# A change to a kernel

A Trainium2 kernel in raw Bass. Each change is traced through the code before it is run; then its result is given, and at the end why.

## The inputs

From the reference program:

~~~python
D_MODEL = 1024
BATCH = 1
SEQ = 256
DEPTH = 1
DEC_BATCH = 8
DEC_SEQ = 1
PAST_LEN = 1024
PAGE_SIZE = 128
N_HEADS = 16
N_KV_HEADS = 2
HEAD_DIM = 64
GROUP = N_HEADS // N_KV_HEADS
WINDOW = 128
ATTN_W = N_HEADS * HEAD_DIM
KV_W = N_KV_HEADS * HEAD_DIM
D_RNN = 1280
N_RNN_BLOCKS = 10
RNN_BLOCK = D_RNN // N_RNN_BLOCKS
CONV_W = 4
LRU_C = 8.0
N_EXPERTS = 32
TOP_K = 4
D_FF = 1024
SWIGLU_LIMIT = 7.0
SWIGLU_ALPHA = 1.702
MOE_BLOCK = 128
LN_EPS = 1e-5
DEEPNORM_ALPHA = (2 * DEPTH) ** 0.25
DEEPNORM_BETA = (8 * DEPTH) ** -0.25
PROJ_SPLITS = [ATTN_W, KV_W, KV_W, D_RNN, D_RNN, D_MODEL, D_MODEL]
PROJ_W = sum(PROJ_SPLITS)
kernel_name = "hybrid_swa_rglru_moe_deepnorm_step"
~~~

The reference program's inputs, by name, type and shape:

~~~text
x_prompt: float32 [1, 256, 1024]
x_sample: float32 [8, 1, 1024]
cache_k: float32 [1, 8, 128, 2, 64]
cache_v: float32 [1, 8, 128, 2, 64]
state_conv: float32 [1, 8, 3, 1280]
state_h: float32 [1, 8, 1280]
w_in: float32 [1, 1024, 5888]
attn_sinks: float32 [1, 16]
conv_w: float32 [1, 4, 1280]
conv_b: float32 [1, 1280]
rg_wa: float32 [1, 10, 128, 128]
rg_ba: float32 [1, 1280]
rg_wx: float32 [1, 10, 128, 128]
rg_bx: float32 [1, 1280]
rg_lambda: float32 [1, 1280]
w_attn_out: float32 [1, 1024, 1024]
w_rnn_out: float32 [1, 1280, 1024]
w_out: float32 [1, 1024, 1024]
ln1_g: float32 [1, 1024]
ln1_b: float32 [1, 1024]
w_router: float32 [1, 1024, 32]
b_router: float32 [1, 32]
w_up: float32 [1, 32, 1024, 2048]
b_up: float32 [1, 32, 2048]
w_down: float32 [1, 32, 1024, 1024]
b_down: float32 [1, 32, 1024]
ln2_g: float32 [1, 1024]
ln2_b: float32 [1, 1024]
~~~

## The kernel

This version passes the check below. Parts that the changes do not touch are left out, as marked.

~~~python
from contextlib import ExitStack
import numpy as np
import concourse.bass as bass
from concourse import mybir
F32 = mybir.dt.float32
F32R = mybir.dt.float32r
I32 = mybir.dt.int32
ALU = mybir.AluOpType
ACT = mybir.ActivationFunctionType
AX = mybir.AxisListType
P = 128
D = 1024
SEQ, DECB = 256, 8
T = SEQ + DECB
KD = D // P
TILES = [(0, 128), (128, 128), (256, 8)]
# ... lines 17 to 23 left out
NE, TOPK, DFF = 32, 4, 1024
FT = 2 * DFF // P
# ... lines 26 to 32 left out
MAXOVER = 16
NB = NE + MAXOVER
NCOL = NB + 2
BIG = 4096.0
INVALID = 1e30
RING = 6
SLOT = 2048
SPLITS = 4
UPC = 8
NG = 4
# ... lines 43 to 47 left out
C_OV = C_SLOPE + 1
C_EIDX = C_OV + MAXOVER
C_W = C_EIDX + 1
# ... lines 51 to 94 left out
    for n, (name, idx, _, _) in enumerate(tiles):
# ... lines 96 to 108 left out
def build(nc, a):
    chunks, tiles, order, NPC = plan()
    NCH = len(chunks)
    CH_AO, CH_RO, CH_OUT, CH_LN, CH_BUP = NPC, NPC + 4, NPC + 12, NPC + 16, NPC + 17
    NT1 = len(tiles)
    N_GATES = max(n for n in range(NT1) if tiles[n][0] == "i") + 1
    def flat(name):
        ap = a[name]
        return ap[0]
    with ExitStack() as whole:
        def sb(name, shape, dt=F32, scope=whole):
            return scope.enter_context(nc.sbuf_tensor(name, shape, dt))
        def sem(name):
            return whole.enter_context(nc.semaphore(name))
        bank = [whole.enter_context(nc.psum_tensor(f"bank{i}", [P, 512], F32)) for i in range(8)]
        const = sb("const", [P, C_W])
        ident = const[:, C_ID:C_ID + P]
        stack = const[:, C_STACK:C_STACK + CAP]
# ... lines 127 to 133 stand in the diff
        bup = sb("bup", [P, FT, NB])
        tablei = sb("tablei", [1, NB + 2], I32)
        ones = sb("ones", [P, P])
        stats = sb("stats", [P, 3, 12])
        mv = sb("mv", [P, 3, 2])
        sd = sb("sd", [P, 3])
        rstd = sb("rstd", [P, 3])
        warm = sb("warm", [P, 1])
        epsc = sb("epsc", [P, 1])
        early = ExitStack()
        xT = sb("xT", [P, KD, T], scope=early)
# ... lines 145 to 192 left out
        rt = rgf[:, 0:768].rearrange("p (i t e) -> p i t e", i=8, t=3)
        lgt = rgf[:, 768:864].rearrange("p (t e) -> p t e", t=3)
        m8 = rgf[:, 864:888].rearrange("p (t e) -> p t e", t=3)
        rsm = rgf[:, 888:900].rearrange("p (i t) -> p i t", i=4)
        posmT = rgf[0:NE, 900:900 + T]
        ov = rgf[0:NE, 1164:1172]
        selm = rgf[0:NE, 1172:1172 + NB]
# ... lines 200 to 204 left out
        hi = sb("hi", [P, SPLITS, SLOT], F32R, scope=late)
        lo = sb("lo", [P, SPLITS, SLOT], F32R, scope=late)
# ... lines 207 to 209 left out
        xh = sb("xh", [P, 3, D], F32R, scope=late)
        xl = sb("xl", [P, 3, D], F32R, scope=late)
# ... lines 212 to 219 left out
        yT = sb("yT", [P, KD, T], scope=late)
# ... lines 221 to 230 left out
        loaded = [sem(f"loaded{i}") for i in range(RING)]
# ... lines 232 to 289 left out
        top_ready = sem("top_ready")
        exp_ready = sem("exp_ready")
        mask_ready = sem("mask_ready")
        count_done = sem("count_done")
        over_ready = sem("over_ready")
        start_done = sem("start_done")
        route_ready = sem("route_ready")
        route_turned = sem("route_turned")
# ... lines 298 to 303 stand in the diff
        gated_ready = sem("gated_ready")
        gathered = sem("gathered")
        gx_ready = sem("gx_ready")
        gx_turned = sem("gx_turned")
        gated_turned = sem("gated_turned")
        gt_ready = sem("gt_ready")
        xh_ready = sem("xh_ready")
        xl_ready = sem("xl_ready")
        xg_ready = sem("xg_ready")
        split_free = sem("split_free")
        hi_ready = sem("hi_ready")
        lo_ready = sem("lo_ready")
# ... lines 316 to 323 left out
        y_ready = sem("y_ready")
        combined = sem("combined")
        added = sem("added")
        y_cleared = sem("y_cleared")
# ... lines 328 to 334 stand in the diff
        def loads(c):
            return sum(2 if chunks[x][0] == "ln1" else 1 for x in range(c % RING, min(c + 1, NCH), RING)) \
                + sum(2 if (x - NCH) % 12 < UPC else 1 for x in range(NCH, c + 1) if x % RING == c % RING)
        def chunk_ready(e, c):
            e.wait_ge(loaded[c % RING], 16 * loads(c))
        def low_ready(e, i, b):
            if i in ON_POOL:
                e.wait_ge(lo_pool_ready, b * len(ON_POOL) + (ON_POOL.index(i) + 1))
            else:
                e.wait_ge(lo_ready, b * len(ON_DVE) + (ON_DVE.index(i) + 1))
# ... lines 345 to 347 left out
        LOADED0 = [16 * loads(NCH + i) for i in range(12)]
        PER_BLOCK = [16 * (loads(NCH + i + 12) - loads(NCH + i)) for i in range(12)]
        block = whole.enter_context(nc.Block())
        @block.sync
        def _(sp):
            win = flat("w_in").rearrange("(k p) n -> p k n", p=P)
            wao = flat("w_attn_out").rearrange("(k p) n -> p k n", p=P)
            wro = flat("w_rnn_out").rearrange("(k p) n -> p k n", p=P)
            wout = flat("w_out").rearrange("(k p) n -> p k n", p=P)
            w_up = a["w_up"].rearrange("l e d (h j n) -> (l e d) h j n", h=2, j=NG)
            w_down = a["w_down"].rearrange("l e d n -> (l e d) n")
            def used(c):
                if c < NPC:
                    sp.wait_ge(tile_done, max(n for n in range(NT1) if tiles[n][2] == c) + 1)
                elif c < CH_RO:
                    sp.wait_ge(out_done, 2 * (c - CH_AO) + 2)
                elif c < CH_OUT:
                    sp.wait_ge(out_done, 8 + c - CH_RO + 1)
                elif c < CH_LN:
                    sp.wait_ge(mix_done, 3)
# ... lines 368 to 374 stand in the diff
            sp.dma_start(xtok[0:DECB, 2, :], a["x_sample"][:, 0, :]).then_inc(s_x, 16)
            for c, (kind, at0) in enumerate(chunks):
                if c >= RING:
                    used(c - RING)
                if kind == "win":
                    pieces = [(slot(c).rearrange("p (k n) -> p k n", k=KD), win[:, :, at0:at0 + 256])]
                elif kind in ("wa", "wx"):
                    pieces = [(slot(c)[:, 0:DR].rearrange("p (n d) -> p n d", n=RT),
                               flat("rg_" + kind).rearrange("n c d -> c n d"))]
                elif kind == "wao":
                    pieces = [(slot(c).rearrange("p (k n) -> p k n", k=KD), wao[:, :, at0:at0 + 256])]
                elif kind == "wro":
                    pieces = [(slot(c)[:, 0:DR].rearrange("p (k n) -> p k n", k=RT), wro[:, :, at0:at0 + P])]
                elif kind == "wout":
                    pieces = [(slot(c).rearrange("p (k n) -> p k n", k=2), wout[:, at0:at0 + 2, :])]
                elif kind == "ln1":
                    pieces = [(slot(c)[:, 0:D], a["ln1_g"].partition_broadcast(P)),
                              (slot(c)[:, D:2 * D], a["ln1_b"].partition_broadcast(P))]
                else:
                    pieces = [(slot(c)[0:NE, :], flat("b_up"))]
                for dst, src in pieces:
                    sp.dma_start(dst, src).then_inc(loaded[c % RING], 16)
            def moe_chunk(i, row0):
                c = NCH + i
                if i < UPC:
                    j, half = i // 2, i % 2
                    for h in range(2):
                        src = w_up[bass.ds(row0 + half * 512, 512), h, j, :].rearrange("(k p) n -> p k n", p=P)
                        dst = slot(c).rearrange("p (k h n) -> p k h n", k=4, h=2)[:, :, h, :]
                        sp.dma_start(dst, src).then_inc(loaded[c % RING], 16)
                    return
                src = w_down[bass.ds(row0 + (i - UPC) * 256, 256), :].rearrange("(k p) n -> p k n", p=P)
                dst = slot(c).rearrange("p (k n) -> p k n", k=2)
                sp.dma_start(dst, src).then_inc(loaded[c % RING], 16)
            for i in range(12):
                if i < RING:
                    used(NCH + i - RING)
                else:
                    low_ready(sp, i - RING, 0)
                moe_chunk(i, 0)
            sp.wait_ge(table_ready, 1)
            blocks = sp.value_load(tablei[0:1, NB:NB + 1], min_val=NE, max_val=NB)
            with sp.Fori(1, blocks) as b:
                e = sp.value_load(tablei[0:1, bass.ds(b, 1)], min_val=0, max_val=NE - 1)
                row0 = e * D
                before = b - 1
                for i in range(12):
                    if i < RING:
                        low_ready(sp, 12 + i - RING, before)
# ... lines 424 to 433 stand in the diff
                sp.dma_start(dst, xtok[0:n, t, :]).then_inc(y_out, 16)
            sp.wait_ge(y_out, 48)
        @block.gpsimd
        def _(pool):
# ... lines 438 to 456 left out
            blocks = pool.value_load(tablei[0:1, NB:NB + 1], min_val=NE, max_val=NB)
            with pool.Fori(0, blocks) as b:
                for i in ON_POOL:
                    pool.wait_ge(hi_ready, b * 12 + (i + 1))
                    pool.tensor_tensor(lo[:, i % SPLITS, :], slot(NCH + i), hi[:, i % SPLITS, :].bitcast(F32),
                                       ALU.subtract).then_inc(lo_pool_ready, 1)
        @block.scalar
        def _(act):
# ... lines 465 to 473 left out
            act.dma_start(sink[:, :], a["attn_sinks"].partition_broadcast(P)).then_inc(s_misc, 16)
# ... lines 475 to 479 left out
            act.dma_start(wr[:, :, :], flat("w_router").rearrange("(k p) e -> p k e", p=P)).then_inc(s_bd, 16)
            act.dma_start(brb[:, :], a["b_router"].partition_broadcast(P)).then_inc(s_bd, 16)
            def turned_x(g, frm, ready, done):
                act.wait_ge(ready, g + 1)
                if g < 4:
                    t, d0 = g // 2, 4 * (g % 2)
                    act.activation(xT[:, d0:d0 + 4, t * P:(t + 1) * P],
                                   bank[frm][:, :].rearrange("p (d n) -> p d n", d=4), ACT.Copy).then_inc(done, 1)
                else:
                    act.activation(xT[:, :, SEQ:T], bank[frm][:, 0:64].rearrange("p (d n) -> p d n", d=KD),
                                   ACT.Copy).then_inc(done, 1)
            for g in range(5):
                turned_x(g, g, x_turned, xT_ready)
            def exps(h):
                act.wait_ge(max_ready, h + 1)
                for blk in range(2):
                    last = act.activation(lg[:, h % 2, blk, :], lg[:, h % 2, blk, :], ACT.Exp,
                                          bias=negm[:, blk, h:h + 1], accum_out=rsum[:, blk, h:h + 1])
                last.then_inc(probs_ready, 1)
            for what, n in order:
                if what == "tile":
                    name, idx, _, _ = tiles[n]
# ... lines 502 to 510 left out
                    elif name in ("r", "i"):
# ... lines 512 to 514 left out
                        ins = act.activation((rg if name == "r" else ig)[:, idx, :], ps, ACT.Identity,
                                             bias=par[:, col:col + 1])
# ... lines 517 to 519 left out
                elif what == "kvturn":
                    act.wait_ge(lam_in, 1)
                    act.activation(lamt[:, 2, :], lamt[:, 1, :], ACT.Exp, scale=-1.0).then_inc(lam_exp, 1)
# ... lines 523 to 525 left out
                    act.activation(ktok[:, :], bank[6][:, 256:384], ACT.Copy).then_inc(kv_ready, 1)
                    act.activation(kv8[:, :, :], bank[7][0:DECB, 0:256].rearrange("p (b n) -> p b n", b=2), ACT.Copy)\
                        .then_inc(kv_ready, 1)
                elif what == "step":
                    h = n - 1
                    if 0 <= h < NH:
# ... lines 532 to 534 left out
                        act.activation(pT[:, h % 2, :], bank[6][:, 0:384], ACT.Copy).then_inc(pT_ready, 1)
                    h = n - 2
                    if 0 <= h < NH:
                        act.wait_ge(pv_done, h + 1)
                        act.activation(otok[:, :, h * HD:(h + 1) * HD],
                                       bank[7][:, (h % 4) * P:(h % 4 + 1) * P].rearrange("p (b n) -> p b n", b=2),
                                       ACT.Copy).then_inc(o_ready, 1)
                    if n < NH:
                        exps(n)
                    if n == NH + 1:
                        act.wait_ge(den_in, 1)
                        act.activation(esk[:, :, :], esk[:, :, :], ACT.Exp).then_inc(sinkexp, 1)
                elif what == "parturn":
                    pass
                elif what == "gate" and n == 0:
                    act.wait_ge(tile_evac, N_GATES)
                    act.activation(rg[:, :, :], rg[:, :, :], ACT.Sigmoid).then_inc(gates_done, 1)
# ... lines 552 to 557 left out
                    act.activation(ig[:, :, :], ig[:, :, :], ACT.Sigmoid).then_inc(gates_done, 1)
# ... lines 559 to 575 left out
                else:
                    if n == 0:
                        for j in range(2):
                            act.wait_ge(s_kt, j + 1)
                            act.activation(kcT[:, 4 * j:4 * j + 4, :],
                                           bank[4 + j][:, :].rearrange("p (b n) -> p b n", b=4), ACT.Copy)\
                                .then_inc(s_kte, 1)
                    elif n == 1:
                        act.wait_ge(s_sm, 1)
                        act.activation(slog, slog, ACT.Exp).then_inc(s_ex, 1)
                        act.activation(srow[:, 1, :], srow[:, 1, :], ACT.Exp).then_inc(s_ex, 1)
                    elif n == 2:
                        act.wait_ge(s_ptt, 1)
                        act.activation(pTs, bank[4][:, 0:P].rearrange("p (b h) -> p b h", b=DECB), ACT.Copy)\
                            .then_inc(s_pte, 1)
            act.wait_ge(tile_evac, NT1)
            act.activation(ga[:, :, :], ga[:, :, :], ACT.Sigmoid).then_inc(gates_done, 1)
            act.activation(gb[:, :, :], gb[:, :, :], ACT.Sigmoid).then_inc(gates_done, 1)
            for g, (c0, w) in enumerate(((0, 512), (512, 512), (1024, 256))):
                act.wait_ge(pack_turned, g + 1)
                act.activation(rows[:, c0:c0 + w], bank[5 + g][0:20, 0:w], ACT.Copy).then_inc(rows_ready, 1)
            def root(t, ready, done):
# ... lines 598 to 612 stand in the diff
                act.wait_ge(gathered, count)
                for h in range(2):
                    ins = act.activation(gx[:, h * 512:(h + 1) * 512], bank[6 + h][:, :], ACT.Copy)
                ins.then_inc(gx_ready, 1)
            def take_turned(count):
                act.wait_ge(gx_turned, count)
                for h in range(2):
                    ins = act.activation(xg[:, 4 * h:4 * h + 4, :],
                                         bank[6 + h][:, :].rearrange("p (d n) -> p d n", d=4), ACT.Copy)
                ins.then_inc(xg_ready, 1)
            def take_gt(count):
                act.wait_ge(gated_turned, count)
                act.activation(gt[:, :], bank[7][:, 0:T], ACT.Copy).then_inc(gt_ready, 1)
            def take_y(before):
                act.wait_ge(split_free, before * 12 + SPLITS)
                for j in range(2):
                    act.activation(ysb[:, j * 512:(j + 1) * 512], bank[4 + j][:, :], ACT.Copy).then_inc(y_ready, 1)
# ... lines 630 to 640 stand in the diff
                        act.wait_ge(hT_done, b * NG + (j - 1))
                    act.activation(hsb[:, j % 2, :], bank[j % 2][:, :], ACT.Copy).then_inc(up_taken, 1)
                def sigmoid(j):
# ... lines 644 to 673 stand in the diff
            for t in range(3):
                root(t, var2_ready, sd2_ready)
        @block.tensor
        def _(pe):
            pe.wait_ge(s_const, 16)
            pe.wait_ge(s_x, 48)
            def turn_x(g, to, done):
                if g < 4:
                    t, d0 = g // 2, 4 * (g % 2)
                    for j in range(4):
                        last = pe.transpose(bank[to][:, j * P:(j + 1) * P], xtok[:, t, (d0 + j) * P:(d0 + j + 1) * P],
                                            ident)
                else:
                    for d in range(KD):
                        last = pe.transpose(bank[to][:, d * 8:d * 8 + 8], xtok[0:DECB, 2, d * P:(d + 1) * P],
# ... lines 689 to 724 left out
            for what, n in order:
                if what == "tile":
                    name, idx, c, half = tiles[n]
# ... lines 728 to 805 left out
            for m in range(16):
# ... lines 807 to 810 left out
                if m < 8:
                    c, half = CH_AO + m // 2, m % 2
                    w, src, kk = slot(c).rearrange("p (k n) -> p k n", k=KD), oT, KD
                else:
                    c, half = CH_RO + m - 8, 0
# ... lines 816 to 831 left out
            def mix_tile(t, k0, k1):
                t0, n = TILES[t]
                for k in range(k0, k1):
                    chunk_ready(pe, CH_OUT + k // 2)
                    w = slot(CH_OUT + k // 2).rearrange("p (k n) -> p k n", k=2)
                    for h in range(2):
                        last = pe.matmul(mix[t][h][0:n, :], ga[:, k, t0:t0 + n],
                                         w[:, k % 2, h * 512:(h + 1) * 512], start=k == 0, stop=k == KD - 1)
                if k1 == KD:
                    last.then_inc(mix_done, 1)
            def logits(t):
                t0, n = TILES[t]
                pe.wait_ge(x1T_ready, (2, 4, 5)[t])
                for k in range(KD):
                    last = pe.matmul(bank[LOGITS[t]][0:n, 0:NE], xT[:, k, t0:t0 + n], wr[:, k, :],
                                     start=k == 0, stop=k == KD - 1)
                last.then_inc(logits_done, 1)
            mix_tile(0, 0, KD)
            mix_tile(1, 0, KD)
            pe.wait_ge(x1_ready, 1)
            turn_x(0, TURN_TO[0], x1_turned)
            turn_x(1, TURN_TO[1], x1_turned)
            mix_tile(2, 0, KD // 2)
            pe.wait_ge(s_bd, 32)
            logits(0)
# ... lines 857 to 867 stand in the diff
                for u in range(t):
                    pe.matmul(bank[6][0:n, t * NE:(t + 1) * NE], ones[:, 0:n], mask(u, P), start=u == 0, stop=False)
                pe.matmul(bank[6][0:n, t * NE:(t + 1) * NE], const[0:n, C_TRI:C_TRI + n], mask(t, n),
                          start=t == 0, stop=True)
            for t, (t0, n) in enumerate(TILES):
# ... lines 873 to 875 left out
            pe.matmul(bank[7][0:NE, 8:9], const[0:NE, C_TRI:C_TRI + NE], ov[:, 1:2], start=True, stop=True)
            pe.matmul(bank[7][0:1, 16:17], ov[:, 1:2], ones[0:NE, 0:1], start=True, stop=True).then_inc(start_done, 1)
            pe.wait_ge(route_ready, 3)
            for t, (t0, n) in enumerate(TILES):
                pe.transpose(bank[0][0:NE, t0:t0 + n], rt[0:n, 6, t, :], ident[0:n, 0:n])
                last = pe.transpose(bank[1][0:NE, t0:t0 + n], rt[0:n, 7, t, :], ident[0:n, 0:n])
            last.then_inc(route_turned, 1)
            pe.wait_ge(routeT_ready, 1)
            for t, (t0, n) in enumerate(TILES):
# ... lines 885 to 894 stand in the diff
            pe.wait_ge(table_ready, 1)
            blocks = pe.value_load(tablei[0:1, NB:NB + 1], min_val=NE, max_val=NB)
            def gather(h):
                for part, x in ((0, xh), (1, xl)):
                    for t, (_, n) in enumerate(TILES):
# ... lines 900 to 905 left out
            def turn_gathered(count):
                pe.wait_ge(gx_ready, count)
                for d in range(KD):
# ... lines 909 to 911 left out
            def turn_gates():
                for t, (t0, n) in enumerate(TILES):
                    last = pe.transpose(bank[7][:, t0:t0 + n], gated[0:n, t, :], ident[0:n, 0:n])
                last.then_inc(gated_turned, 1)
            def combine(tiles_, added_before):
                for d in tiles_:
                    if d >= 2:
# ... lines 919 to 933 stand in the diff
                    if j >= 2 and half == 0:
                        pe.wait_ge(up_taken, b * NG + (j - 1))
                    h_ = hi[:, i % SPLITS, :].rearrange("p (k n) -> p k n", k=4)
                    l_ = lo[:, i % SPLITS, :].rearrange("p (k n) -> p k n", k=4)
                    pe.wait_ge(hi_ready, b * 12 + (i + 1))
                    for k in range(4):
                        pe.matmul(bank[j % 2][:, :], xg[:, 4 * half + k, :], h_[:, k, :],
                                  start=half == 0 and k == 0, stop=False)
                    low_ready(pe, i, b)
                    for k in range(4):
                        last = pe.matmul(bank[j % 2][:, :], xg[:, 4 * half + k, :], l_[:, k, :],
                                         start=False, stop=half == 1 and k == 3)
                    last.then_inc(split_free, 1)
                def down(i):
                    pe.wait_ge(at_ready, b * NG + (i - UPC + 1))
                    for part, src in ((0, hi), (1, lo)):
                        if part == 0:
                            pe.wait_ge(hi_ready, b * 12 + (i + 1))
# ... lines 952 to 959 left out
                    last.then_inc(split_free, 1)
                def turn_up(j):
                    pe.wait_ge(up_taken, b * NG + (j + 1))
                    pe.wait_ge(hT_taken, b * NG + (j + 1))
# ... lines 964 to 970 left out
                pe.wait_ge(gated_ready, b + 1)
# ... lines 972 to 998 left out
                down(11)
            pe.wait_ge(gated_ready, blocks + 1)
            pe.wait_ge(xg_ready, blocks + 1)
            turn_gates()
# ... lines 1003 to 1009 stand in the diff
                    o = bank[2 * t + h][0:n, :]
                    pe.matmul(o, gateT[:, t0:t0 + n], bdown[:, h * 512:(h + 1) * 512], start=True, stop=False)
                    for j in range(4):
                        last = pe.matmul(o[:, j * P:(j + 1) * P], yT[:, 4 * h + j, t0:t0 + n], ident,
# ... lines 1014 to 1016 left out
        def _(dve):
            steps = [0]
            def link(ins):
                steps[0] += 1
                ins.then_inc(v, 1)
                dve.wait_ge(v, steps[0])
            link(dve.memset(warm[:, :], 0.0))
# ... lines 1024 to 1057 left out
            def softmax_head(h):
# ... lines 1059 to 1065 left out
                dve.tensor_reduce(rmax[:, h % 2, :], lg[:, h % 2, :, :], AX.X, ALU.max).then_inc(scores_taken, 1)
# ... lines 1067 to 1106 left out
            for what, n in order:
# ... lines 1108 to 1118 left out
                elif what == "sample" and n == 1:
# ... lines 1120 to 1130 left out
                    dve.tensor_tensor(slog, slog, srow[:, 0, :].unsqueeze(2).broadcast_to([NH, DECB, P]),
                                      ALU.subtract).then_inc(s_sm, 1)
# ... lines 1133 to 1138 left out
                elif what == "sample" and n == 3:
                    dve.wait_ge(s_pv, 1)
                    ps = bank[5][:, 0:P].rearrange("p (b h) -> p b h", b=DECB)
                    for g in range(2):
                        for q in range(2):
                            dst = oT[q * 64:q * 64 + 64, 4 * g:4 * g + 4, SEQ:T].rearrange("p f b -> p b f")
# ... lines 1145 to 1148 left out
                if what == "step" and n == NH + 1:
                    dve.wait_ge(probs_ready, NH)
                    dve.wait_ge(max_ready, NH)
                    dve.tensor_tensor(esk[:, :, :], negm[:, :, :],
                                      sink[:, :].unsqueeze(1).broadcast_to([P, 2, NH]), ALU.add).then_inc(den_in, 1)
# ... lines 1154 to 1162 left out
            for m in range(16):
# ... lines 1164 to 1167 left out
                else:
# ... lines 1169 to 1171 left out
                    dve.tensor_tensor(ga[:, f, :], ga[:, f, :], gb[:, f, :], ALU.add).then_inc(merged_ready, 1)
# ... lines 1173 to 1180 left out
            def normalise(t, sd_sem, g_row, b_row, done):
                n = TILES[t][1]
                x = xtok[0:n, t, :]
                dve.wait_ge(sd_sem, t + 1)
                link(dve.reciprocal(rstd[0:n, t:t + 1], sd[0:n, t:t + 1]))
                link(dve.tensor_scalar(x, x, mv[0:n, t, 0:1], rstd[0:n, t:t + 1], ALU.subtract, ALU.mult))
                link(dve.tensor_tensor(x, x, g_row[0:n, :], ALU.mult))
                dve.tensor_tensor(x, x, b_row[0:n, :], ALU.add).then_inc(done, 1)
            R = lambda i, t, n: rt[0:n, i, t, :]
            def select(t):
                n = TILES[t][1]
                dve.wait_ge(logits_done, t + 1)
                l = lgt[0:n, t, :]
                v4 = m8[0:n, t, TOPK - 1:TOPK]
                link(dve.tensor_tensor(l, bank[LOGITS[t]][0:n, 0:NE], brb[0:n, :], ALU.add))
                link(dve.max(m8[0:n, t, :], l))
                dve.tensor_scalar(rsm[0:n, 0, t:t + 1], m8[0:n, t, 0:1], -1.0, None, ALU.mult).then_inc(top_ready, 1)
                dve.tensor_scalar(R(1, t, n), l, v4, None, ALU.is_equal)
                link(dve.tensor_scalar(R(0, t, n), l, v4, None, ALU.is_gt))
                link(dve.tensor_reduce(rsm[0:n, 1, t:t + 1], R(0, t, n), AX.X, ALU.add))
                link(dve.tensor_scalar(rsm[0:n, 1, t:t + 1], rsm[0:n, 1, t:t + 1], -1.0, float(TOPK),
                                       ALU.mult, ALU.add))
                link(dve.tensor_tensor_scan(R(2, t, n), ones[0:n, 0:NE], R(1, t, n), 0.0, ALU.mult, ALU.add))
# ... lines 1204 to 1209 stand in the diff
            for t in range(3):
                dve.wait_ge(mix_done, t + 1)
                moments(t, mixed[t], var_ready)
                normalise(t, sd_ready, slot(CH_LN)[:, 0:D], slot(CH_LN)[:, D:2 * D], x1_ready)
# ... lines 1214 to 1234 stand in the diff
                src, dst = (j, j + 1) if j < 4 else (4, 1)
                ins = dve.scalar_tensor_tensor(out=ov[:, dst:dst + 1], in0=count, scalar=float(j * CAP),
                                               in1=ov[:, src:src + 1], op0=ALU.is_gt, op1=ALU.add)
                if j < 4:
# ... lines 1239 to 1244 stand in the diff
            link(dve.tensor_copy(ov[:, 5:6], bank[7][0:NE, 8:9]))
            link(dve.tensor_tensor(ov[:, 6:7], ov[:, 5:6], ov[:, 1:2], ALU.add))
            link(dve.tensor_scalar(ohw[:, 0, :], oi, ov[:, 5:6], None, ALU.is_ge))
            link(dve.scalar_tensor_tensor(out=ohw[:, 1, :], in0=oi, scalar=ov[:, 6:7], in1=ohw[:, 0, :],
                                          op0=ALU.is_lt, op1=ALU.mult))
            link(dve.tensor_scalar(ohw[:, 2, :], oi, ov[:, 5:6], None, ALU.subtract))
            link(dve.tensor_scalar(ohw[:, 2, :], ohw[:, 2, :], -float(CAP), -float(CAP), ALU.mult, ALU.add))
            dve.memset(negj[:, 0:NE], 0.0)
# ... lines 1253 to 1278 stand in the diff
                    ins = dve.tensor_scalar(onehot[0:n, t, CAP:2 * CAP], iota[0:n, 0:CAP], posb[0:n, col, t], None, ALU.is_equal)
                ins.then_inc(done, 1)
            def gates(col, done):
                for t, (_, n) in enumerate(TILES):
                    ins = dve.tensor_scalar(gated[0:n, t, :], iota[0:n, :], posb[0:n, col, t], gateb[0:n, col, t],
                                            ALU.is_equal, ALU.mult)
                ins.then_inc(done, 1)
            def add(d, count):
                dve.wait_ge(combined, count)
# ... lines 1288 to 1306 stand in the diff
                    o = glin[:, j % 2, :, :]
                    chain(dve.tensor_tensor(o, ps[:, :, 0:CAP],
                                            bup[:, 4 * j:4 * j + 4, bass.ds(b, 1)].broadcast_to([P, 4, CAP]), ALU.add))
                    dve.tensor_tensor(o, o, ps[:, :, CAP:P], ALU.add).then_inc(hT_taken, 1)
                    dve.wait_ge(hT_taken, b * NG + (j + 3))
                    dve.tensor_scalar(o[:, 0:2, :], o[:, 0:2, :], LIMIT, None, ALU.min).then_inc(glu_ready, 1)
                    dve.tensor_scalar(o[:, 2:4, :], o[:, 2:4, :], LIMIT + 1, None, ALU.min).then_inc(lin_ready, 1)
                def activate(j):
                    dve.wait_ge(sig_ready, b * NG + (j + 1))
                    dve.wait_ge(lin_ready, b * NG + (j + 1))
# ... lines 1317 to 1319 left out
                    chain(dve.scalar_tensor_tensor(out=o, in0=glin[:, j % 2, 2:4, :], scalar=1.0 - LIMIT, in1=o,
                                                   op0=ALU.max, op1=ALU.mult))
                    chain(dve.tensor_copy(high, o))
                    dve.tensor_tensor(low, o, high.bitcast(F32), ALU.subtract).then_inc(at_ready, 1)
# ... lines 1324 to 1366 stand in the diff
OUTS = [("o_yp", (1, SEQ, D)), ("o_ys", (DECB, 1, D)), ("o_kp", (1, 1, WIN, NKV, HD)), ("o_vp", (1, 1, WIN, NKV, HD)),
        ("o_cp", (1, 1, CONV - 1, DR)), ("o_hp", (1, 1, DR)), ("o_ks", (1, DECB, WIN, NKV, HD)),
        ("o_vs", (1, DECB, WIN, NKV, HD)), ("o_cs", (1, DECB, CONV - 1, DR)), ("o_hs", (1, DECB, DR))]
def kernel(**inputs):
# ... lines 1371 to 1382 left out
    return tuple(r.results[0]["out_" + name] for name, _ in OUTS)
~~~

## The check

Each version is built for the chip and then run in the instruction-level simulator with its race detector on. The run must end, and the outputs must be finite and agree with the reference within bounds. A version can fail by a data race, a semaphore race, a deadlock, NaN or inf, wrong values, a read of memory that it has not written, or a refusal by the build. The simulator fills memory that was never written with NaN and refuses most reads of bytes that still belong to an earlier tile.

## Change 1, to the kernel above

~~~diff
--- before.py
+++ after.py
@@ -127,7 +127,8 @@
         iota = const[:, C_IOTA:C_IOTA + P]
         raw = sb("raw", [P, RING, SLOT])
         xtok = sb("xtok", [P, 3, D])
-        bdown = raw[0:NE, 1, 0:D]
+        ln2 = raw[:, NCH % RING, :]
+        bdown = raw[0:NE, (NCH + 1) % RING, 0:D]
         gateT = sb("gateT", [NE, T])
         posb = sb("posb", [P, NCOL, 3])
         gateb = sb("gateb", [P, NCOL, 3])
@@ -298,6 +299,7 @@
         routeT_ready = sem("routeT_ready")
         table_done = sem("table_done")
         table_ready = sem("table_ready")
+        bup_ready = sem("bup_ready")
         v = sem("v")
         vm = sem("vm")
         onehot_ready = sem("onehot_ready")
@@ -328,7 +330,7 @@
         final_done = sem("final_done")
         var2_ready = sem("var2_ready")
         sd2_ready = sem("sd2_ready")
-        ln2_loaded = sem("ln2_loaded")
+        biases_loaded = sem("biases_loaded")
         fin_ready = sem("fin_ready")
         def slot(c):
             return raw[:, c % RING, :]
@@ -368,7 +370,7 @@
                 elif c == CH_LN:
                     sp.wait_ge(x1_ready, 3)
                 else:
-                    sp.wait_ge(table_done, 1)
+                    sp.wait_ge(table_done, 2)
             sp.dma_start(const[:, :], a["consts"]).then_inc(s_const, 16)
             for t in range(2):
                 sp.dma_start(xtok[:, t, :], a["x_prompt"][0, t * P:(t + 1) * P, :]).then_inc(s_x, 16)
@@ -424,10 +426,10 @@
                     else:
                         low_ready(sp, i - RING, b)
                     moe_chunk(i, row0)
-            sp.wait_ge(split_free, blocks * 12 + SPLITS)
-            sp.dma_start(raw[:, 0, 0:D], a["ln2_g"].partition_broadcast(P)).then_inc(ln2_loaded, 16)
-            sp.dma_start(raw[:, 0, D:2 * D], a["ln2_b"].partition_broadcast(P)).then_inc(ln2_loaded, 16)
-            sp.dma_start(bdown, flat("b_down")).then_inc(ln2_loaded, 16)
+            sp.wait_ge(split_free, blocks * 12 + (SPLITS + 8 - 12))
+            sp.dma_start(ln2[:, 0:D], a["ln2_g"].partition_broadcast(P)).then_inc(loaded[NCH % RING], 16)
+            sp.dma_start(ln2[:, D:2 * D], a["ln2_b"].partition_broadcast(P)).then_inc(loaded[NCH % RING], 16)
+            sp.dma_start(bdown, flat("b_down")).then_inc(biases_loaded, 16)
             for t, (t0, n) in enumerate(TILES):
                 sp.wait_ge(fin_ready, t + 1)
                 dst = a["o_yp"][0, t0:t0 + n, :] if t < 2 else a["o_ys"][:, 0, :]
@@ -598,15 +600,27 @@
                 n = TILES[t][1]
                 act.wait_ge(ready, t + 1)
                 act.activation(sd[0:n, t:t + 1], mv[0:n, t, 1:2], ACT.Sqrt, bias=epsc[0:n, :]).then_inc(done, 1)
+            def exponentials(t):
+                n = TILES[t][1]
+                act.wait_ge(top_ready, t + 1)
+                act.activation(rt[0:n, 5, t, :], lgt[0:n, t, :], ACT.Exp, bias=rsm[0:n, 0, t:t + 1])\
+                    .then_inc(exp_ready, 1)
             for t, (_, n) in enumerate(TILES):
                 root(t, var_ready, sd_ready)
                 for g in ((0, 1), (2, 3), (4,))[t]:
                     turned_x(g, TURN_TO[g], x1_turned, x1T_ready)
                 act.activation(xh[0:n, t, :], xtok[0:n, t, :], ACT.Copy).then_inc(xh_ready, 1)
-            for t, (_, n) in enumerate(TILES):
-                act.wait_ge(top_ready, t + 1)
-                act.activation(rt[0:n, 5, t, :], lgt[0:n, t, :], ACT.Exp, bias=rsm[0:n, 0, t:t + 1])\
-                    .then_inc(exp_ready, 1)
+                if t == 1:
+                    exponentials(0)
+                    exponentials(1)
+            exponentials(2)
+            act.activation(warm[:, :], warm[:, :], ACT.Sigmoid)
+            def split(i, b):
+                c = NCH + i
+                act.wait_ge(split_free, b * 12 + (i + 1))
+                act.wait_ge(loaded[c % RING], b * PER_BLOCK[i] + LOADED0[i])
+                act.activation(hi[:, i % SPLITS, :], slot(c), ACT.Copy).then_inc(hi_ready, 1)
+            split(0, 0)
             act.wait_ge(table_ready, 1)
             blocks = act.value_load(tablei[0:1, NB:NB + 1], min_val=NE, max_val=NB)
             def take_gather(count):
@@ -630,11 +644,6 @@
             take_gather(1)
             take_turned(1)
             with act.Fori(0, blocks) as b:
-                def split(i):
-                    c = NCH + i
-                    act.wait_ge(split_free, b * 12 + (i + 1))
-                    act.wait_ge(loaded[c % RING], b * PER_BLOCK[i] + LOADED0[i])
-                    act.activation(hi[:, i % SPLITS, :], slot(c), ACT.Copy).then_inc(hi_ready, 1)
                 def take_up(j):
                     act.wait_ge(split_free, b * 12 + (SPLITS + 2 * j + 2))
                     if j >= 2:
@@ -644,30 +653,29 @@
                     act.wait_ge(glu_ready, b * NG + (j + 1))
                     act.activation(sig[:, j % 2, :, :], glin[:, j % 2, 0:2, :], ACT.Sigmoid, scale=SALPHA)\
                         .then_inc(sig_ready, 1)
-                act.activation(warm[:, :], warm[:, :], ACT.Sigmoid)
-                split(0)
-                split(1)
-                split(2)
+                split(1, b)
+                split(2, b)
+                split(3, b)
                 take_y(b)
-                split(3)
-                split(4)
+                split(4, b)
                 take_up(0)
-                split(5)
+                split(5, b)
                 take_gt(b + 2)
-                split(6)
+                split(6, b)
                 take_up(1)
-                split(7)
+                split(7, b)
                 sigmoid(0)
-                split(8)
+                split(8, b)
                 take_up(2)
-                split(9)
+                split(9, b)
                 sigmoid(1)
-                split(10)
+                split(10, b)
                 sigmoid(2)
                 take_up(3)
-                split(11)
+                split(11, b)
                 take_gather(b + 2)
                 sigmoid(3)
+                split(0, b + 1)
                 take_turned(b + 2)
             take_y(blocks)
             take_gt(blocks + 2)
@@ -857,11 +865,13 @@
             pe.wait_ge(x1_ready, 2)
             turn_x(2, TURN_TO[2], x1_turned)
             turn_x(3, TURN_TO[3], x1_turned)
-            mix_tile(2, KD // 2, KD)
+            mix_tile(2, KD // 2, KD - 2)
             logits(1)
+            mix_tile(2, KD - 2, KD)
             pe.wait_ge(x1_ready, 3)
             turn_x(4, TURN_TO[4], x1_turned)
             logits(2)
+            pe.sem_inc(split_free, SPLITS)
             pe.wait_ge(mask_ready, 3)
             mask = lambda t, n: rt[0:n, 4, t, :]
             for t, (t0, n) in enumerate(TILES):
@@ -885,10 +895,11 @@
                 pe.matmul(bank[2][0:n, t * NB:(t + 1) * NB], posmT[:, t0:t0 + n], selm[:, :], start=True, stop=False)
                 pe.matmul(bank[2][0:n, t * NB:(t + 1) * NB], ones[0:NE, 0:n], negj[:, :], start=False, stop=True)
                 pe.matmul(bank[3][0:n, t * NB:(t + 1) * NB], gateT[:, t0:t0 + n], selm[:, :], start=True, stop=True)
-            pe.matmul(bank[7][0:1, 32:32 + NB], const[0:NE, C_EIDX:C_EIDX + 1], selm[:, :], start=True, stop=True)
+            last = pe.matmul(bank[7][0:1, 32:32 + NB], const[0:NE, C_EIDX:C_EIDX + 1], selm[:, :], start=True, stop=True)
+            last.then_inc(table_done, 1)
             chunk_ready(pe, CH_BUP)
             for f in range(FT):
-                bk, o = (5, f * NB) if f < 8 else (6, (f - 8) * NB)
+                bk, o = (0, f * NB) if f < 8 else (1, (f - 8) * NB)
                 last = pe.matmul(bank[bk][:, o:o + NB], slot(CH_BUP)[0:NE, f * P:(f + 1) * P], selm[:, :],
                                  start=True, stop=True)
             last.then_inc(table_done, 1)
@@ -919,15 +930,15 @@
                         pe.wait_ge(added, added_before + (d - 1))
                     pe.matmul(bank[CBANK[d % 2]][:, 0:T], ysb[:, d * P:(d + 1) * P], gt[:, :], start=True, stop=True)\
                         .then_inc(combined, 1)
+            pe.sem_inc(gated_turned, 1)
             pe.wait_ge(onehot_ready, 1)
             pe.wait_ge(xh_ready, 3)
             pe.wait_ge(xl_ready, 3)
             gather(0)
             gather(1)
             turn_gathered(1)
-            pe.sem_inc(split_free, SPLITS)
-            pe.sem_inc(gated_turned, 1)
             pe.wait_ge(y_cleared, 2)
+            pe.wait_ge(bup_ready, 2)
             with pe.Fori(0, blocks) as b:
                 def up(i):
                     j, half = i // 2, i % 2
@@ -1003,7 +1014,7 @@
             pe.wait_ge(gt_ready, blocks + 1)
             pe.wait_ge(y_ready, blocks * 2 + 2)
             combine(range(KD), blocks * 8)
-            pe.wait_ge(ln2_loaded, 48)
+            pe.wait_ge(biases_loaded, 16)
             pe.wait_ge(added, blocks * 8 + 8)
             for t, (t0, n) in enumerate(TILES):
                 for h in range(2):
@@ -1204,6 +1215,19 @@
                 link(dve.scalar_tensor_tensor(out=R(3, t, n), in0=R(2, t, n), scalar=rsm[0:n, 1, t:t + 1],
                                               in1=R(1, t, n), op0=ALU.is_le, op1=ALU.mult))
                 dve.tensor_tensor(R(4, t, n), R(0, t, n), R(3, t, n), ALU.add).then_inc(mask_ready, 1)
+            def softmax(t):
+                n = TILES[t][1]
+                dve.wait_ge(mask_ready, t + 1)
+                dve.wait_ge(exp_ready, t + 1)
+                link(dve.tensor_tensor(R(5, t, n), R(5, t, n), R(4, t, n), ALU.mult))
+                link(dve.tensor_reduce(rsm[0:n, 2, t:t + 1], R(5, t, n), AX.X, ALU.add))
+                link(dve.reciprocal(rsm[0:n, 3, t:t + 1], rsm[0:n, 2, t:t + 1]))
+                link(dve.tensor_scalar(R(7, t, n), R(5, t, n), rsm[0:n, 3, t:t + 1], None, ALU.mult))
+            def low_tokens(t):
+                n = TILES[t][1]
+                dve.wait_ge(xh_ready, t + 1)
+                dve.tensor_tensor(xl[0:n, t, :], xtok[0:n, t, :], xh[0:n, t, :].bitcast(F32), ALU.subtract)\
+                    .then_inc(xl_ready, 1)
             chunk_ready(dve, CH_LN)
             dve.wait_ge(s_bd, 32)
             mixed = [(bank[4], bank[5]), (bank[6], bank[7]), (bank[2], bank[3])]
@@ -1214,21 +1238,15 @@
                 if t == 1:
                     select(0)
                     dve.memset(onehot[:, :, :].bitcast(F32), 0.0)
-            select(1)
+                    low_tokens(0)
+                    select(1)
+            softmax(0)
+            softmax(1)
+            low_tokens(1)
+            dve.memset(yT[:, :, :], 0.0)
             select(2)
-            dve.memset(yT[:, :, :], 0.0)
-            dve.wait_ge(mask_ready, 3)
-            for t, (_, n) in enumerate(TILES):
-                dve.wait_ge(exp_ready, t + 1)
-                link(dve.tensor_tensor(R(5, t, n), R(5, t, n), R(4, t, n), ALU.mult))
-                link(dve.tensor_reduce(rsm[0:n, 2, t:t + 1], R(5, t, n), AX.X, ALU.add))
-                link(dve.reciprocal(rsm[0:n, 3, t:t + 1], rsm[0:n, 2, t:t + 1]))
-                link(dve.tensor_scalar(R(7, t, n), R(5, t, n), rsm[0:n, 3, t:t + 1], None, ALU.mult))
+            softmax(2)
             dve.wait_ge(count_done, 1)
-            for t, (_, n) in enumerate(TILES):
-                link(dve.scalar_tensor_tensor(out=R(6, t, n), in0=bank[6][0:n, t * NE:(t + 1) * NE], scalar=BIG,
-                                              in1=R(4, t, n), op0=ALU.add, op1=ALU.mult))
-                dve.tensor_scalar(R(6, t, n), R(6, t, n), BIG, None, ALU.subtract).then_inc(route_ready, 1)
             count = bank[7][0:NE, 0:1]
             link(dve.tensor_scalar(ov[:, 2:3], count, float(CAP), None, ALU.is_gt))
             for j in range(2, 5):
@@ -1239,6 +1257,10 @@
                     link(ins)
                 else:
                     ins.then_inc(over_ready, 1)
+            for t, (_, n) in enumerate(TILES):
+                link(dve.scalar_tensor_tensor(out=R(6, t, n), in0=bank[6][0:n, t * NE:(t + 1) * NE], scalar=BIG,
+                                              in1=R(4, t, n), op0=ALU.add, op1=ALU.mult))
+                dve.tensor_scalar(R(6, t, n), R(6, t, n), BIG, None, ALU.subtract).then_inc(route_ready, 1)
             dve.wait_ge(start_done, 1)
             dve.wait_ge(over_ready, 1)
             oi = const[0:NE, C_OV:C_OV + MAXOVER]
@@ -1253,26 +1275,18 @@
             dve.tensor_tensor(negj[:, NE:NB], ohw[:, 2, :], ohw[:, 1, :], ALU.mult)
             dve.tensor_copy(selm[:, 0:NE], ident[0:NE, 0:NE])
             dve.tensor_copy(selm[:, NE:NB], ohw[:, 1, :])
-            dve.wait_ge(xh_ready, 3)
-            for t, (_, n) in enumerate(TILES):
-                dve.tensor_tensor(xl[0:n, t, :], xtok[0:n, t, :], xh[0:n, t, :].bitcast(F32), ALU.subtract)\
-                    .then_inc(xl_ready, 1)
-            dve.memset(bank[4][:, :], 0.0).then_inc(y_cleared, 1)
             dve.wait_ge(route_turned, 1)
             dve.tensor_copy(posmT[:, :], bank[0][0:NE, 0:T])
             dve.tensor_copy(gateT[:, :], bank[1][0:NE, 0:T]).then_inc(routeT_ready, 1)
+            low_tokens(2)
+            for y in range(2):
+                dve.memset(bank[4 + y][:, :], 0.0).then_inc(y_cleared, 1)
             dve.wait_ge(table_done, 1)
             for t, (_, n) in enumerate(TILES):
                 dve.tensor_copy(posb[0:n, 1:1 + NB, t], bank[2][0:n, t * NB:(t + 1) * NB])
                 dve.tensor_copy(gateb[0:n, 1:1 + NB, t], bank[3][0:n, t * NB:(t + 1) * NB])
-            for half in range(2):
-                dst = bup[:, :, :].rearrange("p (j h f) n -> p j h f n", j=NG, h=2)[:, :, half, :, :]
-                dve.tensor_scalar(dst, bank[5 + half][:, 0:8 * NB].rearrange("p (j f n) -> p j f n", j=NG, f=2),
-                                  float(half), None, ALU.add)
             dve.tensor_copy(tablei[0:1, 0:NB], bank[7][0:1, 32:32 + NB])
             link(dve.tensor_scalar(tablei[0:1, NB:NB + 1], bank[7][0:1, 16:17], float(NE), None, ALU.add))
-            dve.memset(bank[5][:, :], 0.0).then_inc(y_cleared, 1)
-            dve.wait_ge(y_cleared, 2)
             dve.wait_ge(s_out, 16 * N_OUT)
             def one_hot(col, done):
                 for t, (_, n) in enumerate(TILES):
@@ -1288,19 +1302,28 @@
                 dve.tensor_tensor(yT[:, d, :], yT[:, d, :], bank[CBANK[d % 2]][:, 0:T], ALU.add)\
                     .then_inc(added, 1)
             one_hot(bass.ds(1, 1), onehot_ready)
+            gates(bass.ds(0, 1), gated_ready)
             dve.sem_inc(hT_taken, 2)
             dve.sem_inc(table_ready, 1)
+            dve.wait_ge(table_done, 2)
+            for half in range(2):
+                dst = bup[:, :, :].rearrange("p (j h f) n -> p j h f n", j=NG, h=2)[:, :, half, :, :]
+                dve.tensor_scalar(dst, bank[half][:, 0:8 * NB].rearrange("p (j f n) -> p j f n", j=NG, f=2),
+                                  float(half), None, ALU.add)\
+                    .then_inc(bup_ready, 1)
+            dve.wait_ge(bup_ready, 2)
             blocks = dve.value_load(tablei[0:1, NB:NB + 1], min_val=NE, max_val=NB)
+            def split(i, b):
+                dve.wait_ge(hi_ready, b * 12 + (i + 1))
+                dve.tensor_tensor(lo[:, i % SPLITS, :], slot(NCH + i), hi[:, i % SPLITS, :].bitcast(F32),
+                                  ALU.subtract).then_inc(lo_ready, 1)
+            split(0, 0)
             with dve.Fori(0, blocks) as b:
                 inner = [0]
                 def chain(ins):
                     inner[0] += 1
                     ins.then_inc(vm, 1)
                     dve.wait_ge(vm, b * CHAIN + inner[0])
-                def split(i):
-                    dve.wait_ge(hi_ready, b * 12 + (i + 1))
-                    dve.tensor_tensor(lo[:, i % SPLITS, :], slot(NCH + i), hi[:, i % SPLITS, :].bitcast(F32),
-                                      ALU.subtract).then_inc(lo_ready, 1)
                 def clamp(j):
                     dve.wait_ge(hT_done, b * NG + (j + 1))
                     ps = bank[2 + j % 2][:, :].rearrange("p (f n) -> p f n", f=4)
@@ -1324,43 +1347,41 @@
                 def adds(*tiles_):
                     for d in tiles_:
                         add(d, b * 8 + (d + 1))
-                split(0)
-                split(1)
-                dve.wait_ge(gated_turned, b + 1)
-                gates(bass.ds(b, 1), gated_ready)
-                split(3)
-                split(4)
+                split(1, b)
+                split(3, b)
+                split(4, b)
+                split(5, b)
+                clamp(0)
+                adds(0, 1)
                 dve.wait_ge(gathered, b + 1)
                 one_hot(bass.ds(b + 2, 1), onehot_ready)
-                split(5)
-                clamp(0)
-                adds(0, 1)
                 adds(2)
-                split(7)
+                split(7, b)
                 activate(0)
                 clamp(1)
                 adds(3, 4)
-                split(8)
+                split(8, b)
                 adds(5)
                 activate(1)
                 adds(6)
-                split(9)
+                split(9, b)
                 clamp(2)
                 adds(7)
                 activate(2)
                 clamp(3)
-                split(11)
+                split(11, b)
                 activate(3)
+                split(0, b + 1)
+                dve.wait_ge(gated_turned, b + 2)
+                gates(bass.ds(b + 1, 1), gated_ready)
                 assert inner[0] == CHAIN
-            dve.wait_ge(gated_turned, blocks + 1)
-            gates(bass.ds(blocks, 1), gated_ready)
             for d in range(KD):
                 add(d, blocks * 8 + (d + 1))
-            dve.wait_ge(ln2_loaded, 48)
+            dve.wait_ge(loaded[NCH % RING], blocks * PER_BLOCK[0] + LOADED0[0])
             for t in range(3):
                 dve.wait_ge(final_done, t + 1)
                 moments(t, (bank[2 * t], bank[2 * t + 1]), var2_ready)
-                normalise(t, sd2_ready, raw[:, 0, 0:D], raw[:, 0, D:2 * D], fin_ready)
+                normalise(t, sd2_ready, ln2[:, 0:D], ln2[:, D:2 * D], fin_ready)
 INS = ["x_prompt", "x_sample", "cache_k", "cache_v", "state_conv", "state_h", "w_in", "attn_sinks", "conv_w", "conv_b",
        "rg_wa", "rg_ba", "rg_wx", "rg_bx", "rg_lambda", "w_attn_out", "w_rnn_out", "w_out", "ln1_g", "ln1_b",
        "w_router", "b_router", "w_up", "b_up", "w_down", "b_down", "ln2_g", "ln2_b"]
~~~

### Trace

1. Hunks in order.
- `ln2` and `bdown` become views of ring slots NCH % 6 and (NCH+1) % 6.
- `bup_ready` is new; `ln2_loaded` becomes `biases_loaded`.
- SP waits `table_done` 2 for the b_up slot. Its tail waits `split_free` blocks*12, and ln2 counts on `loaded[NCH % RING]`.
- ACT: exponentials move forward, `split(0, 0)` precedes the `table_ready` wait, and `split(0, b + 1)` comes after `sigmoid(3)` and before `take_turned(b + 2)` in each trip.
- PE: logits(1) moves inside mix_tile(2); `sem_inc(split_free, 4)` follows logits(2); `table_done` gets two increments; b_up products go to banks 0 and 1; `gated_turned` is seeded earlier; a `bup_ready` wait is added.
- DVE: softmax and `low_tokens` are split per tile, the yT clear moves up, overflow work precedes route work, bank 4/5 clears are joined, gates run one block ahead, and adds and splits are reordered.

2. Does the new router order cycle? DVE at t=1 emits `x1_ready` 2, runs select(0), then `low_tokens(0)` waiting `xh_ready` 1, which ACT gives at t=0. select(1) needs `logits_done` 2. PE needs `x1T_ready` 4, from ACT's turned_x(3), which precedes exponentials(0). exponentials(1) needs `top_ready` 2 from select(1). DVE t=2 needs `mix_done` 3, which PE gives after logits(1), and ACT's root(2) needs `var_ready` 3. No edge points back.

3. logits(1) now runs between k=5 and k=6 of mix_tile(2), in banks 2 and 3. The LOGITS values are left out. The old code ran logits(1) after that mix completed and before `x1_ready` 3, so banks 2 or 3 would have been overwritten before their moments. A separate bank therefore follows, and `first_mm` clears bits only in its own bank. The partial sums survive.

4. `softmax(t)` waits `mask_ready` and `exp_ready` at t+1. For t=0,1,2 every R4 and R5 is complete. R7 is linked before `route_ready`, so the transposes of rt 6 and 7 read finished data. Moving the overflow work first reads bank 7 while PE waits for `over_ready`. DVE then reads bank 6 while PE writes bank 7 columns 8 and 16: two different banks.

5. Banks 0 and 1: DVE copies both to posmT and gateT, then increments `routeT_ready`; PE waits on that before it reaches the b_up products. Eight columns of 48 take 384 of 512 floats. DVE reads them after `table_done` 2, and PE's first up(0) into bank 0 follows `pe.wait_ge(bup_ready, 2)`. DVE also waits on `bup_ready` before clamp reads bup. The first `table_done` covers banks 2, 3 and 7, which are all DVE reads at value 1; PE then writes only 0 and 1.

6. Bank 4/5 clears come after `route_turned`, when mixing, logits and turning are finished. ACT's take_y(0) has no wait on `y_cleared`. Is it ordered? The later `link(dve.tensor_scalar(tablei...))` waits for completion on the FIFO VectorE before `sem_inc(table_ready, 1)`, and ACT waits on that. The removed DVE wait on `y_cleared` is covered the same way, and posb and gateb copies also precede that link.

7. Early hi write. `pe.sem_inc(split_free, SPLITS)` is not attached to a matmul; the Trainium skill's PSUM page says a trailing sequencer increment does not show that earlier matmuls completed. Can hi[0] overwrite live xT? ACT first runs exponentials(2), needing `top_ready` 3, after DVE's wait on `logits_done` 3, which is attached to the last matmul. That chain closes it.

8. This write no longer follows `dve.wait_ge(s_out, 16 * N_OUT)`. hi[0] is 8192 bytes in the late scope. xT, 8*264*4 = 8448 bytes, is first in the early scope. Whether late starts at xT, and which tensors feed the output DMAs, is left out. The same limit applies to xl against ga at `low_tokens(0)`, yT against wr or brb, and hi[0] against rgf. No printed line shows an overlap.

9. Load for split(0,0): chunks NCH to NCH+3 need `mix_done` 3; NCH+4 needs `x1_ready` 3; NCH+5 needs `table_done` 2. Chunk 0 does not need `table_ready`, so this ACT wait ends.

10. `split_free` counts: split(i,b) waits b*12+i+1, with seed 4. split(0,b+1) waits b*12+13, nine real frees, so i=8 has released hi slot 0. For b=0 that is 13; for b=1, 25. DVE's lo follows through `hi_ready` (b+1)*12+1. DVE's nine splits keep their order 0,1,3,4,5,7,8,9,11, so `low_ready` values hold. split(3,b) and take_y(b) both wait b*12+4, met by down(11) of the former block.

11. Last trip: ACT waits `loaded` at blocks*PER_BLOCK[0]+LOADED0[0]. Chunk 0 counts two DMAs, and the two ln2 DMAs give exactly 32. SP needs `split_free` blocks*12, eight real frees in the last block, so raw slots of i=6 and i=7 have been consumed; up(7) does not depend on the surplus split. The surplus hi and lo hold finite ln2 values and are not used. The earlier increments on this semaphore landed before i=6 was split, so no mixed count meets the wait. DVE's final wait has the same value; bdown has its own 16.

12. Gates: the seed makes `gated_turned` 1; turn_gates in trip b makes b+2. DVE waits b+2, writes column b+1, and makes `gated_ready` b+2. The first trip uses column 0 at count 1; after the last, the count is blocks+1 as PE expects. take_gt(b+2) matches too.

13. DVE now does clamp(0) and adds(0,1) before one_hot(b+2). PE's in-loop placement of gather is left out. ACT takes the gather after take_up(3), late in the trip, and gather uses banks 6 and 7, consistent with coming after early combines. The vm chain calls are unchanged in number, so CHAIN holds.

14. The riskiest access is ACT's first hi write. Reuse of xT closes by `top_ready` 3, while overlap with other early storage stays undecided by printed lines. Every printed count balances, including the surplus split closed by the two ln2 DMAs. The forecast is a pass, with a hidden-overlay race as the main alternative.

Verdict before the run: it passes the check (chance of passing: 75 in 100).

### Result

The version passed the check.

## Why change 1 passed

A near version failed with a data race:

~~~text
PsumBankConflict: PSUM bank conflict (core 0): PE WRITE(bank0) and the earlier DVE READ(bank0) both use PSUM bank 0, partitions 0-31, and nothing orders them: the earlier instruction is DVE instruction #354 and engine PE is only synchronized with DVE instructions through #350.
Prior Instruction I-3208 : DVE TensorScalarPtr wait:S[table_done]>=2 out=[dt.float32@bup_set:[[768, 128], [192, 4], [1, 96]]] in=[dt.float32@bank0_set:[[512, 128], [1, 384]], 0] op0=AluOpType.add reverse0=False op1=AluOpType.bypass reverse1=False apply_transpose=False is_tensor_scalar_addr=False is_scalar_tensor_tensor=False is_tensor_tensor_scan=False negate_second_output=False  update:S[v]++1
[cut]
~~~

From that version to this one:

~~~diff
--- before.py
+++ after.py
@@ -300,4 +300,5 @@
         table_done = sem("table_done")
         table_ready = sem("table_ready")
+        bup_ready = sem("bup_ready")
         v = sem("v")
         vm = sem("vm")
@@ -426,9 +427,7 @@
                         low_ready(sp, i - RING, b)
                     moe_chunk(i, row0)
-            last_block = blocks - 1
-            low_ready(sp, 12 - RING, last_block)
+            sp.wait_ge(split_free, blocks * 12 + (SPLITS + 8 - 12))
             sp.dma_start(ln2[:, 0:D], a["ln2_g"].partition_broadcast(P)).then_inc(loaded[NCH % RING], 16)
             sp.dma_start(ln2[:, D:2 * D], a["ln2_b"].partition_broadcast(P)).then_inc(loaded[NCH % RING], 16)
-            low_ready(sp, 13 - RING, last_block)
             sp.dma_start(bdown, flat("b_down")).then_inc(biases_loaded, 16)
             for t, (t0, n) in enumerate(TILES):
@@ -940,4 +939,5 @@
             turn_gathered(1)
             pe.wait_ge(y_cleared, 2)
+            pe.wait_ge(bup_ready, 2)
             with pe.Fori(0, blocks) as b:
                 def up(i):
@@ -1311,7 +1311,6 @@
                 dve.tensor_scalar(dst, bank[half][:, 0:8 * NB].rearrange("p (j f n) -> p j f n", j=NG, f=2),
                                   float(half), None, ALU.add)\
-                    .then_inc(v, 1)
-            steps[0] += 2
-            dve.wait_ge(v, steps[0])
+                    .then_inc(bup_ready, 1)
+            dve.wait_ge(bup_ready, 2)
             blocks = dve.value_load(tablei[0:1, NB:NB + 1], min_val=NE, max_val=NB)
             def split(i, b):
~~~

The riskiest place is the move of the b_up products to banks 0 and 1. DVE now reads them after `dve.sem_inc(table_ready, 1)`, so PE's wait on `table_ready` no longer covers those reads. PE's first `up(0)` writes `bank[0]`. In the passing version each DVE read carries `.then_inc(bup_ready, 1)` and PE runs `pe.wait_ge(bup_ready, 2)` before its loop, so both reads are complete before the first write.

The near version put those increments on `v`, on which no printed PE line waits, and PE had no `bup_ready` wait. The message names that pair: the PE write and the DVE instruction #354 both use bank 0, with PE synchronized only through #350. #354's source is `bank0_set` with 384 columns and its update is `S[v]++1`, so it is the `half` 0 read.

Before the change the products sat in banks 5 and 6, and the reads preceded the `table_ready` increment on DVE, which PE awaited.

The deciding rule is in the message and the PSUM page: two engines on one bank and quadrant must be ordered. On the chip the PSUM page describes a `PSUM_COLLISION` with wrong reads; this pair was not run there.

The near version's other differing lines, at SP's tail, are not in the message.

The trace in hindsight. The forecast was right. Step 5 decided it: it quoted `pe.wait_ge(bup_ready, 2)` before up(0) into bank 0, which is the pair in the near version's message. The recount agrees: 8 columns of 48 give 384 of 512; seed 4 plus 9 frees gives 13; the last block's 8 frees give `blocks * 12`; two ln2 DMAs give 32. Step 4 rests on PE's `over_ready` wait, which is not printed, and step 3 infers LOGITS from the old order. Step 8 left open the overlap of early and late storage, and step 13 the place of gather. The pass settles these for the simulator, not for the chip.

To carry over. When PSUM reads move past the semaphore increment that used to cover them, or their products move to another bank, check that the next engine to write that bank waits on an increment that covers those reads, such as one attached to them or one that the reading engine issues after it has waited for them; an increment that only the reading engine awaits does not do it alone.
